# A change to a kernel

A Trainium2 kernel in raw Bass. Each change is traced through the code before it is run; then its result is given, and at the end why.

## The inputs

From the reference program:

~~~python
D_MODEL = 1024
BATCH = 1
SEQ = 256
DEPTH = 1
GLA_HEADS = 4
GLA_DK = 64
GLA_DV = 128
GLA_RANK = 16
GLA_TAU = 16.0
GLA_CHUNK = 64
MOBA_HEADS = 8
MOBA_HD = 64
MOBA_BLOCK = 256
MOBA_TOPK = 3
MOBA_QCHUNK = 64
ROPE_THETA = 10000.0
MIX_WIDTH = GLA_HEADS * GLA_DV + MOBA_HEADS * MOBA_HD
IN_SPLITS = (GLA_HEADS * GLA_DK, GLA_HEADS * GLA_DK, GLA_HEADS * GLA_DV, GLA_HEADS * GLA_DV,
             GLA_RANK, MOBA_HEADS * MOBA_HD, MOBA_HEADS * MOBA_HD, MOBA_HEADS * MOBA_HD)
IN_WIDTH = sum(IN_SPLITS)
PEER_HEADS = 8
PEER_NKEYS = 128
PEER_N = PEER_NKEYS * PEER_NKEYS
PEER_QDIM = 256
PEER_TOPK = 16
PEER_TOKCHUNK = 128
EPS = 1e-6
DEPTH_2 = 2
PLE_DIM = 256
BLOCK = 128
SB_HEADS = 8
SB_DIM = 64
SB_WIDTH = SB_HEADS * SB_DIM
HG_HEADS = 4
HG_DK = 128
HG_DV = 128
HG_QK = HG_HEADS * HG_DK
HG_V = HG_HEADS * HG_DV
HG_CHUNK = 64
AB_SPLITS = [SB_WIDTH] * 3 + [HG_QK] * 2 + [HG_V] * 2
AB_IN = sum(AB_SPLITS)
AB_OUT = SB_WIDTH + HG_V
SW_HEADS = 16
SW_KV_HEADS = 4
def setup_inputs(seed=0):
    out = dict(first_inputs(seed))
    for name, value in second_inputs(seed + 1).items():
        if name != "x":
            out[name + "_2"] = value
    return out
def setup_inputs(seed=0):
    import zlib
    import numpy as np
    out = dict(_drawn_inputs(seed))
    spreads = {}
    factors = {'gla_b_alpha': 2.838,
     'gla_out_norm_w': 4.944,
     'moba_q_norm_w': 8.0,
     'moba_k_norm_w': 8.0,
     'mix_scale': 5.554,
     'norm2_w': 25.589,
     'mix_norm_2': 3.925,
     'hg_out_norm_2': 7.07,
     'q_norm_2': 8.0,
     'k_norm_2': 8.0,
     'sinks_2': 64.0,
     'ffn_norm_2': 3.456,
     'ffn_conv_b_2': 3.612,
     'ple_norm_2': 64.0,
     'rel_bias_2': 4.992}
    for name, (base, spread) in spreads.items():
        noise = np.random.default_rng([zlib.crc32(name.encode()), seed]).standard_normal(out[name].shape)
        drawn = base * np.exp(spread * noise) if base else spread * noise
        out[name] = __import__('jax').numpy.asarray(drawn.astype(out[name].dtype))
    for name, factor in factors.items():
        out[name] = (out[name] * factor).astype(out[name].dtype)
    return out
~~~

## The kernel

This version passes the check below. Parts that the changes do not touch are left out, as marked.

~~~python
from contextlib import ExitStack
import numpy as np
import concourse.bass as bass
from concourse import mybir
F32 = mybir.dt.float32
F32R = mybir.dt.float32r
U32 = mybir.dt.uint32
ALU = mybir.AluOpType
ACT = mybir.ActivationFunctionType
AX = mybir.AxisListType.X
P = 128
D = 1024
S = 256
TT = S // P
KC = D // P
# ... lines 16 to 23 left out
FT = DFF // P
LEVELS = [1, 2, 4, 8, 16, 32]
BANK = 512
PLAN = [("vecs", 1), ("norm0_0", 2), ("norm0_1", 2), ("win", 2), ("gr", 1), ("conv", 1), ("relb", 1),
# ... lines 28 to 35 left out
        ("mix1", 4), ("about", 3), ("norm3_0", 2), ("about_last", 1), ("norm3_1", 2), ("up0", FT),
# ... lines 37 to 40 left out
        ("sw_P2", 2), ("sw_O1", 1), ("sw_O2", 1), ("sw_P3", 4), ("mix2", 2), ("sw_O3", 1), ("mix2b", 2)]
SW_UNITS = 4
PLAN += [("cout", 3), ("norm6_0", 2), ("cout_last", 1), ("norm6_1", 2), ("up1", FT),
         ("down1_0", 2), ("norm7_0", 2), ("down1_1", 2), ("pT1", 1), ("gate1_first", 1), ("norm7_1", 2), ("gate1_mid", 1),
         ("proj1_0", 2), ("gate1", 2), ("proj1_1", 2)]
J, N = {}, {}
_at = 0
for _name, _n in PLAN:
    J[_name], N[_name] = _at, _n
    _at += _n
END = {k: J[k] + N[k] for k in J}
def tile_job(name, n, t):
# ... lines 53 to 56 left out
    if name in ("wout", "about", "cout"):
# ... lines 58 to 69 left out
def shape_constants():
# ... lines 71 to 77 left out
    put("ident", np.eye(P))
# ... lines 79 to 87 left out
    pos = np.arange(S, dtype=np.float32).reshape(TT, P)
# ... lines 89 to 109 left out
def build(nc, a, out, at):
    ctx = ExitStack()
    with ctx:
        sems = {}
        def sem(name):
            if name not in sems:
                sems[name] = ctx.enter_context(nc.semaphore(name))
            return sems[name]
        def sb(name, shape, dt=F32):
            return ctx.enter_context(nc.sbuf_tensor(name, shape, dt))
        SLOT, HALF = 4096, 2048
        O_RAW, O_HI, O_LO, O_SCR, O_XN, O_X, O_T, O_PROJ, O_A, O_B, O_END = np.cumsum(
            [0, 2 * SLOT, 2 * SLOT, 2 * SLOT, 4096, TT * D, TT * D, KC * S, 7168, 4096, 4096]).tolist()
        base = -(-nc.sbuf_base // 64) * 64
        sb("arena", [P, O_END])
        def place(name, shape, col, dt=F32):
            return nc.alloc_sbuf_tensor_at(name, shape, dt, offset=base + 4 * col)
        RAW = place("weights_raw", [P, 2 * SLOT], O_RAW)
        WHI = place("weights_hi", [P, 2 * SLOT], O_HI, F32R)
        WLO = place("weights_lo", [P, 2 * SLOT], O_LO, F32R)
        ROWS = place("expert_rows", [P, 6 * SLOT], O_RAW)
        SCR = place("scratch", [P, 4096], O_SCR)
        XN = place("x_norm", [P, TT, D], O_XN)
# ... lines 133 to 138 stand in the diff
        HHI = place("hidden_hi", [P, FT, S], O_PROJ, F32R)
        HLO = place("hidden_lo", [P, FT, S], O_SCR, F32R)
        PROJ_RAW = place("ple_proj_raw", [P, HALF], O_SCR + 2048)
        PROJ_HI = place("ple_proj_hi", [P, HALF], O_PROJ, F32R)
        PROJ_LO = place("ple_proj_lo", [P, HALF], O_PROJ + 2048, F32R)
        A = place("work_a", [P, 4096], O_A)
        B = place("work_b", [P, 4096], O_B)
        PHI = place("ple_hi", [P, 2, S], O_B + 1024, F32R)
        PLO = place("ple_lo", [P, 2, S], O_B + 1536, F32R)
        C = sb("consts", [P, sum(n for _, n in at.values())])
        VEC = sb("vec_cols", [P, 72])
# ... lines 150 to 154 left out
        PS = ctx.enter_context(nc.psum_tensor("ps", [P, 8, BANK], F32))
# ... lines 156 to 158 left out
        ident, cum, suf, incl, ones = (const(n) for n in ("ident", "cum", "suf", "incl", "ones"))
# ... lines 160 to 188 left out
        W_GR = SCR[:, 2048:2048 + KC * GRANK].rearrange("p (c n) -> p c n", c=KC)
        W_ALPHA = SCR[0:GRANK, 2176:2432]
        GRT = SCR[0:GRANK, 2432:2688]
        W_GR_HI, W_GR_LO = (place(f"w_gr_{x}", [P, KC * GRANK], O_SCR + 2688 + n * KC * GRANK, F32R)
                            for n, x in enumerate(("hi", "lo")))
# ... lines 194 to 236 left out
        XP = PS[:, XP_BANK:XP_BANK + 2, :]
# ... lines 238 to 250 left out
        SQT = XN[:, :, :].rearrange("p t d -> p (t d)").rearrange("p (v t) -> p v t", v=8)
# ... lines 252 to 261 left out
        pe_done, evac_done = sem("pe_done"), sem("evac_done")
# ... lines 263 to 277 left out
        RING = 4
        UP_BODIES = FT // RING
# ... lines 280 to 284 left out
        def ffn_and_ple(l):
            off = 3 * l
            down = [(f"down{l}", n, (off + FT + n) % RING, down_w[l, n * 2 * P:(n + 1) * 2 * P].rearrange("(c p) n -> p c n", p=P))
                    for n in range(FP)]
            up = [(f"up{l}", n, (off + n) % RING, None) for n in range(FT)]
            at = off + FT + FP
            gate = [x for n in range(2)
                    for x in chunk(f"gate{l}", n, [(at + 2 * n + h) % RING for h in range(2)], a["ple_gate_2"][l], 512 * n)]
            return up + down + gate + [(f"proj{l}", 0, RING, a["ple_proj_2"][l].rearrange("(c p) n -> p c n", p=P))]
        PIECES = [x for n, c in enumerate(WIN_ORDER) for x in chunk("win", n, ((2, 3), (0, 1))[n % 2], w_in, in_cols[c])]
        PIECES += [x for n in range(2) for x in chunk("wout", n, ((0, 1), (2, 3))[n], a["w_out"][0], 512 * n)]
        PIECES += [("query", n, n % RING, cols512(a["peer_w_query"][0], 256 * n, 256)) for n in range(8)]
        PIECES += [x for n, c in enumerate(AB_ORDER) for x in chunk("ab", n, ((0, 1), (2, 3))[n % 2], ab_in, 512 * c)]
        PIECES += [x for n in range(2) for x in chunk("about", n, ((0, 1), (2, 3))[n], a["ab_w_out_2"][0], 512 * n)]
        PIECES += ffn_and_ple(0)
        PIECES += [x for n in range(3) for x in chunk("c", n, ((1, 2), (3, 0))[n % 2], c_in, 512 * C_ORDER[n])]
        PIECES += [x for n in range(2) for x in chunk("cout", n, ((3, 0), (1, 2))[n], a["c_w_out_2"][0], 512 * n)]
# ... lines 302 to 305 left out
        for name, n, h, src in PIECES:
            w = Piece()
            w.h, w.src, w.before = h, src, holder[h]
            w.cols = slice(h * HALF, (h + 1) * HALF)
            w.raw, w.hi, w.lo = (PROJ_RAW, PROJ_HI, PROJ_LO) if h == RING else (t[:, w.cols] for t in (RAW, WHI, WLO))
            uses[h] += 1
            dmas[h] += 2 if name.startswith("up") else 1
            w.count, w.landed = uses[h], 16 * dmas[h]
            if name.startswith("down"):
                w.used = (sem("down_used"), (FP - 1) * int(name[-1]) + n + 1) if n < FP - 1 else (pe_done, END[name + "_1"])
            elif name.startswith("up"):
# ... lines 317 to 319 left out
            elif name.startswith("proj"):
                w.used = (pe_done, END[name + "_1"])
# ... lines 322 to 327 left out
        def split_hi(eng, copy, name, n):
# ... lines 329 to 332 left out
            copy(w.hi[:, :], w.raw[:, :]).then_inc(hi_ready[w.h], 1)
        def split_lo(eng, name, n):
            w = pieces[name, n]
            eng.wait_ge(raw_loaded[w.h], w.landed)
            eng.wait_ge(hi_ready[w.h], w.count)
            eng.tensor_tensor(w.lo[:, :], w.raw[:, :], w.hi[:, :].bitcast(F32), ALU.subtract).then_inc(lo_ready[w.h], 1)
# ... lines 339 to 345 left out
        def _(sp):
# ... lines 347 to 383 left out
            sp.wait_ge(evac_done, END["relb"])
            sp.dma_start(bias_scratch.rearrange("h (t u) -> h t u", u=PER),
                         BROW[:, 0:PER].unsqueeze(1).broadcast_to([SWH, P, PER])).then_inc(sem("bias_written"), 16)
            sp.wait_ge(pe_done, END["gla_A"])
# ... lines 388 to 391 left out
            sp.wait_ge(evac_done, END["mb_O1"])
# ... lines 393 to 403 left out
            for p in halves(0):
                load("about", p)
            sp.wait_ge(pe_done, END["hg_L5"])
            sp.wait_ge(sem("h_bexp"), 1)
            for p in halves(1):
                load("about", p)
            def ffn_loads(l):
                def load_up(h, col):
                    src = up_w[l].rearrange("(c p) (g n) -> p c g n", p=P, g=2)
                    dst = RAW[:, h * HALF:(h + 1) * HALF].rearrange("p (c g n) -> p c g n", c=KC, g=2)
                    for g in range(2):
                        sp.dma_start(dst[:, :, g, :], src[:, :, g, bass.ds(col, P)]).then_inc(raw_loaded[h], 16)
                def peeled(n):
                    free(f"up{l}", n)
                    load_up(pieces[f"up{l}", n].h, n * P)
                for n in range(RING):
                    peeled(n)
                with sp.Fori(1, UP_BODIES) as i:
                    for q in range(RING):
                        w = pieces[f"up{l}", q]
                        sp.wait_ge(hi_ready[w.h], i + (w.count - 1))
                        sp.wait_ge(lo_ready[w.h], i + (w.count - 1))
                        load_up(w.h, i * (RING * P) + q * P)
                for n in range(RING * UP_BODIES, FT):
# ... lines 428 to 443 left out
            sp.wait_ge(pe_done, END["proj0_1"])
            sp.dma_start(BIAS, bass.AP(bias_scratch.tensor, P - 1, [[PER - 1, P], [P * PER, SWH], [1, 2 * P]])
                         ).then_inc(sem("bias_loaded"), 16)
            for p in range(4):
                load("cout", p)
# ... lines 449 to 455 left out
        def _(pool):
            def split(name, n):
                w = pieces[name, n]
                pool.wait_ge(raw_loaded[w.h], w.landed)
                pool.wait_ge(hi_ready[w.h], w.count)
                for c0 in range(0, HALF, BANK):
                    c = slice(c0, c0 + BANK)
                    ins = pool.tensor_tensor(w.lo[:, c], w.raw[:, c], w.hi[:, c].bitcast(F32), ALU.subtract)
                ins.then_inc(lo_ready[w.h], 1)
# ... lines 465 to 477 left out
            pool.wait_ge(pe_done, END["gla_T"])
# ... lines 479 to 489 left out
            def values(u, q, b, first=False):
                if not first:
# ... lines 492 to 501 left out
            def unit(u, q, first=False, second=False):
                hold("idx_ready", u + 1)
                for b in range(4):
                    if first and b < 2:
# ... lines 506 to 517 left out
                    if b > 0:
                        values(u, q, b - 1, first)
                    elif not first:
                        values(u - 1, 1 - q, 3, second)
            unit(0, 0, first=True)
            unit(1, 1, second=True)
            with pool.Fori(1, UNITS // 2) as i:
                unit(i * 2, 0)
                unit(i * 2 + 1, 1)
            values(UNITS - 1, 1, 3)
            pool.wait_ge(sem("rows_summed"), 4 * UNITS)
            for p in (2, 3, 5, 7, 9, 11, 13):
                split("ab", p)
            pool.wait_ge(sem("h_sufexp"), 1)
            chunk_keys(hKST, hSF, 512, hKK)
# ... lines 533 to 539 stand in the diff
                        pool.wait_ge(sem("silu_done"), i * RING + (FT * l + q + 1))
                        g, u = CT[:, q, 0:S], CT[:, q, S:2 * S]
                        hi = HHI[:, :, :].rearrange("p c t -> p (c t)")[:, bass.ds(i * (RING * S) + q * S, S)]
                        lo = HLO[:, :, :].rearrange("p c t -> p (c t)")[:, bass.ds(i * (RING * S) + q * S, S)]
                        pool.tensor_tensor(hi, g, u, ALU.mult).then_inc(sem("hidden_hi_ready"), 1)
                        pool.tensor_tensor(g, g, u, ALU.mult).then_inc(sem("hidden_full"), 1)
                        pool.wait_ge(sem("hidden_full"), i * RING + (FT * l + q + 1))
                        pool.wait_ge(sem("hidden_hi_ready"), i * RING + (FT * l + q + 1))
                        pool.tensor_tensor(lo, g, hi.bitcast(F32), ALU.subtract).then_inc(sem("hidden_ready"), 1)
                with pool.Fori(0, UP_BODIES) as i:
                    hidden(i, RING)
                hidden(UP_BODIES, FT % RING)
# ... lines 552 to 555 left out
                if l == 0:
# ... lines 557 to 559 left out
                    for p in range(4):
                        split("cout", p)
        @block.scalar
        def _(act):
# ... lines 564 to 573 left out
            def x_hi(j, col=None, pairs=PAIRS, jobs=(0, 1, 2, 3)):
                for n in jobs:
                    m = pairs[n]
                    act.wait_ge(pe_done, j + n + 1)
                    if col is None:
                        ins = act.copy(XHI[:, 2 * m:2 * m + 2, :], PS[:, (j + n) % 8, :].rearrange("p (c t) -> p c t", c=2))
                    for c in range(0 if col is None else 2):
                        f = 2 * m + c
                        ins = nc.scalar.activation(XHI[:, f, :], PS[:, (j + n) % 8, c * S:(c + 1) * S], ACT.Copy,
# ... lines 583 to 587 left out
            def norm_root(k, t, first, second):
                xn = XN_PLE if k in (4, 7) else XN
                root_of = 2 * norm_no[t] + t + 1
                norm_no[t] += 1
                act.wait_ge(*first)
# ... lines 593 to 607 left out
                for m in range(2):
                    cols = slice(m * BANK, (m + 1) * BANK)
# ... lines 610 to 612 left out
            def norm_hi(k, t):
                for half in range(2):
                    j = J[f"norm{k}_{t}"] + half
                    act.wait_ge(pe_done, j + 1)
                    for c in range(4):
                        f = 4 * half + c
                        col = NORM_COL[k] + f
                        ins = nc.scalar.activation(XHI[:, f, t * P:(t + 1) * P], PS[:, j % 8, c * P:(c + 1) * P], ACT.Copy,
                                                   scale=VEC[:, col:col + 1])
                    ins.then_inc(sem("norm_hi_ready"), 1)
            def split(name, n):
                split_hi(act, act.copy, name, n)
# ... lines 625 to 638 left out
            act.copy(W_GR_HI[:, :], SCR[:, 2048:2048 + KC * GRANK]).then_inc(sem("gr_hi_ready"), 1)
# ... lines 640 to 651 left out
            act.wait_ge(evac_done, END["gla_cum"])
# ... lines 653 to 655 left out
            act.wait_ge(evac_done, END["gla_dec"])
# ... lines 657 to 674 left out
            def weights_out(j, t, u=None):
                for m in range(2 * (t + 1)):
# ... lines 677 to 679 left out
                    act.copy(dst, PS[:, (j + m) % 8, :].rearrange("p (b t) -> p b t", b=4)).then_inc(evac_done, 1)
# ... lines 681 to 699 left out
            def residual_norm(k, name, between):
                sqrt_table()
                norm_root(k, 0, *(added(tile_job(name, n, 0)) for n in range(2)))
                norm_hi(k, 0)
                for piece in between:
                    split(*piece)
                norm_root(k, 1, *(added(tile_job(name, n, 1)) for n in range(2)))
                norm_hi(k, 1)
            mixed(0, "wout")
            residual_norm(1, "wout", [("query", 0), ("query", 1)])
# ... lines 710 to 724 left out
            def diag(u, b, wait=True):
# ... lines 726 to 728 left out
                for k in range(4):
                    ins = nc.scalar.activation(DIAG[:, b % 2, k, :], ident, ACT.Copy, scale=r_wt[:, b % 2, k:k + 1])
                ins.then_inc(sem("diag_ready"), 1)
            def act_unit(u, q, first=False, last=False):
                if not last:
                    gate_exp(u + 1)
                for b in range(4):
                    weights(u, q, b)
                    diag(u, b, wait=not (first and b < 2))
# ... lines 738 to 740 left out
            act_unit(0, 0, first=True)
            act_unit(1, 1)
            with act.Fori(1, UNITS // 2 - 1) as i:
# ... lines 744 to 748 left out
            act_unit(UNITS - 1, 1, last=True)
# ... lines 750 to 777 left out
            act.wait_ge(evac_done, END["ab_3"])
            nc.scalar.activation(hq, hq, ACT.Silu).then_inc(sem("h_silu"), 1)
            act.wait_ge(evac_done, END["sb_C"])
            nc.scalar.activation(Z0, Z0, ACT.Exp).then_inc(sem("sb_exp"), 1)
            nc.scalar.activation(Z1, Z1, ACT.Exp).then_inc(sem("sb_exp"), 1)
            act.wait_ge(evac_done, END["hg_B"])
            nc.scalar.activation(hT0, hBT, ACT.Exp).then_inc(sem("h_bexp"), 1)
            for n, L in enumerate(LEVELS):
                if n == 3:
                    act.wait_ge(evac_done, END["hg_suf"])
                    nc.scalar.activation(hSF, hSF, ACT.Exp).then_inc(sem("h_sufexp"), 1)
                    act.wait_ge(evac_done, END["ab_6b"])
                    nc.scalar.activation(hg, hg, ACT.Silu).then_inc(sem("h_silu"), 1)
                act.wait_ge(sem("h_rel"), n + 1)
                e = hE[n % 3].rearrange("p (b i) -> p b i", i=2 * L)
                nc.scalar.activation(e[:, :, L:2 * L], e[:, :, L:2 * L], ACT.Exp).then_inc(sem("h_relexp"), 1)
                nc.scalar.activation(e[:, :, 0:L], e[:, :, 0:L], ACT.Exp, scale=-1.0).then_inc(sem("h_relexp"), 1)
            for p in halves(0):
                split("about", p)
            mixed(1, "about")
# ... lines 798 to 805 stand in the diff
                        nc.scalar.activation(CT[:, q, 0:S], CT[:, q, 0:S], ACT.Silu).then_inc(sem("silu_done"), 1)
                    for q in range(tiles):
                        act.wait_ge(pe_done, i * RING + (j0 + q + 1))
                        for g in range(2):
                            ins = nc.scalar.activation(CT[:, q, g * S:(g + 1) * S], PS[:, (j0 + q) % 8, g * S:(g + 1) * S], ACT.Identity,
                                                       bias=CONV[:, l, bass.ds(i * RING + (3 * 2 * FT + g * FT + q), 1)],
                                                       scale=CONV[:, l, bass.ds(i * RING + (2 * 2 * FT + g * FT + q), 1)])
                        ins.then_inc(sem("tap2_done"), 1)
                        if more is None:
                            w = pieces[f"up{l}", q]
                            act.wait_ge(raw_loaded[w.h], i * 32 + (w.landed + 32))
                            act.copy(w.hi[:, :], w.raw[:, :]).then_inc(hi_ready[w.h], 1)
# ... lines 818 to 821 left out
                    silu(tiles - 1)
                    act.wait_ge(sem("hidden_ready"), i * RING + (FT * l + tiles))
                with act.Fori(0, UP_BODIES - 1) as i:
                    step(i, RING, None)
                ring = [(f"up{l}", n) for n in range(FT)] + [(f"down{l}", n) for n in range(FP)]
                step(UP_BODIES - 1, RING, ring[RING * UP_BODIES:])
                step(UP_BODIES, FT % RING, ring[RING * UP_BODIES + RING:])
                for n in range(RING, FP):
                    split(f"down{l}", n)
            def gate_sigmoid(l, n, t):
# ... lines 832 to 834 left out
                nc.scalar.activation(GATE[:, t, n * BANK:(n + 1) * BANK], PS[:, j % 8, :], ACT.Sigmoid).then_inc(evac_done, 1)
            def act_ple(l, k):
# ... lines 837 to 843 left out
                norm_root(k, 1, added(J[f"down{l}_1"]), added(J[f"down{l}_1"] + 1))
# ... lines 845 to 863 left out
            act_ffn(0, 3, "about")
# ... lines 865 to 872 left out
            for p in halves(0):
                split("cout", p)
            window_roots(1)
            for p in halves(1):
                split("cout", p)
# ... lines 878 to 880 left out
            x_hi(J["mix2"], jobs=(0, 1))
            x_hi(J["mix2b"] - 2, jobs=(2, 3))
            act_ffn(1, 6, "cout")
            act_ple(1, 7)
        @block.vector
        def _(v):
# ... lines 887 to 893 left out
            def bank(j):
                v.wait_ge(pe_done, j + 1)
                return PS[:, j % 8, :]
# ... lines 897 to 910 left out
            def transposed(j, n, dst, col=None):
                for m in range(n):
# ... lines 913 to 916 left out
                    else:
                        freed(nc.vector.tensor_tensor(d, src, bc(VEC[:, col + 2 * m:col + 2 * m + 2], S), ALU.mult), j + m)
# ... lines 919 to 928 left out
            def x_lo(j, col=None, pairs=PAIRS):
                v.wait_ge(evac_done, j)
                for n, m in enumerate(pairs):
# ... lines 932 to 937 left out
                    for c in range(0 if col is None else 2):
                        f = 2 * m + c
                        ins = nc.vector.scalar_tensor_tensor(out=XLO[:, f, :], in0=src[:, c * S:(c + 1) * S],
# ... lines 941 to 949 left out
            def norm_lo(k, t):
                v.wait_ge(evac_done, J[f"norm{k}_{t}"])
                for half in range(2):
                    j = J[f"norm{k}_{t}"] + half
# ... lines 954 to 964 left out
            def evac_cols(name, n, dst, behind=None, order=None, between={}):
                for m in range(n):
                    for t in range(TT):
                        c = order[m] if order else m
                        j = tile_job(name, m, t)
                        freed(nc.vector.tensor_copy(dst[:, t, c * BANK:(c + 1) * BANK], bank(j)), j)
                        if (m, t) in between:
                            between[m, t]()
                    if m + 2 < n and (name, m + 2) not in (("win", 3), ("win", 5)):
                        for p in {"c": halves(m + 2)[1:], "ab": halves(m + 2)[:1], "win": halves(m + 2)}[name]:
                            split_lo(v, name, p)
                    if behind and m in behind:
                        v.wait_ge(evac_done, j + 1)
                        behind[m]()
                v.wait_ge(evac_done, j + 1)
# ... lines 980 to 993 stand in the diff
                norm_rstd(t)
                v.wait_ge(sem("norm_rstd"), t + 1)
                for m in range(2):
                    cols = slice(m * BANK, (m + 1) * BANK)
                    nc.vector.tensor_scalar(XN[:, t, cols], X[:, t, cols], SS[:, 2 + t:3 + t], None, ALU.mult).then_inc(xn_ready[t], 1)
            for t in range(TT):
                split_lo(v, "win", t)
                norm_lo(0, t)
            v.wait_ge(sem("gr_hi_ready"), 1)
            nc.vector.tensor_tensor(W_GR_LO[:, :], SCR[:, 2048:2048 + KC * GRANK], W_GR_HI[:, :].bitcast(F32),
                                    ALU.subtract).then_inc(sem("gr_lo_ready"), 1)
            def early_tables():
                freed(nc.vector.tensor_copy(GRT, bank(J["gr"])[0:GRANK, 0:S]), J["gr"])
# ... lines 1007 to 1013 left out
            def head_norms(view, n, ss, rs, gain, rope=False, ready=None, waiting=None, between=None):
# ... lines 1015 to 1022 left out
                for t in range(TT):
                    x = view[:, t]
                    step(nc.vector.tensor_tensor(x, x, bc(rs[:, t * n:(t + 1) * n], HD), ALU.mult))
                    step(nc.vector.tensor_tensor(x, x, bc(gain, n, 1), ALU.mult), ready if t == TT - 1 else None)
# ... lines 1027 to 1039 left out
                    if between and t == 0:
                        between()
# ... lines 1042 to 1062 left out
            def head_norm(first_job, gates, dst, between=None):
                for t in range(TT):
                    freed(nc.vector.tensor_copy(OUTN[:, t], bank(first_job + t)), first_job + t, True)
                    step(nc.vector.tensor_tensor(SQ[:, t], OUTN[:, t], OUTN[:, t], ALU.mult), wait=(t == 1))
                    if between and t == 0:
                        between()
# ... lines 1069 to 1112 left out
            def moba_out(t):
                attended(t, J[f"mb_O{t}"], t, XN[:, t, 512:1024])
# ... lines 1115 to 1125 left out
            def last_splits():
                for p in halves(5):
                    split_lo(v, "win", p)
            def moba_keys():
                gla_sums()
                moba_qk(1, waiting=gla_scaled, between=last_splits)
# ... lines 1132 to 1155 left out
            head_norm(J["gla_O"], proj_in[:, :, 1024:1536], XN[:, :, 0:512])
            moba_out(1)
            x_lo(J["mix0"], MIX_COL[0], MIX_PAIRS[0])
            for p in halves(1):
                split_lo(v, "wout", p)
            residual_norm(1, "wout")
# ... lines 1162 to 1167 left out
            v.wait_ge(pe_done, END["norm1_0"])
            step(nc.vector.tensor_tensor(XN[:, 0], XN[:, 0], N2W, ALU.mult))
# ... lines 1170 to 1238 left out
            def tokens_to_psum(t):
                tokens, gain = (x.rearrange("p (m n) -> p m n", m=2) for x in (XN[:, t], N2W))
# ... lines 1241 to 1252 left out
            def first_dots(b):
                for k in range(4):
                    dot(0, b, k, XN[:, 0].rearrange("p (m n) -> p m n", m=2))
            def vec_unit(u, q, first=False, finish=True, start=True):
                for b in range(4):
                    if not (first and b < 2):
                        v.wait_ge(sem("gelu_done"), u * 4 + (b - 1))
                    for k in range(4):
                        n = 4 * b + k
                        if not (first and b < 2):
                            dot(u, b, k)
                        if n < 7 and finish and not first:
# ... lines 1265 to 1276 left out
            split_lo(v, "query", 4)
            query_cols(1)
            split_lo(v, "query", 5)
# ... lines 1280 to 1282 left out
            for n in range(6, 8):
                split_lo(v, "query", n)
# ... lines 1285 to 1298 left out
            vec_unit(0, 0, first=True)
            vec_unit(1, 1)
            with v.Fori(1, PH // 2) as i:
# ... lines 1302 to 1305 left out
            with v.Fori(PH // 2, UNITS // 2 - 1) as i:
# ... lines 1307 to 1315 left out
            for p in halves(0):
                split_lo(v, "ab", p)
# ... lines 1318 to 1320 left out
            hq, hf, hi, hg = (proj_ab[:, :, 1536 + 512 * n:2048 + 512 * n] for n in range(4))
# ... lines 1322 to 1330 left out
            def relative(n):
                L, bt, e, _, _ = level(n)
                ref = bt[:, :, L - 1:L].broadcast_to([P, 4 * S // (2 * L), 2 * L])
                step(nc.vector.tensor_tensor(e, bt, ref, ALU.subtract), "h_rel")
            def operands(n):
                L, _, e, qv, kv = level(n)
# ... lines 1337 to 1348 left out
            def sb_logits():
                at_add = at["before_add"][0]
                for m in range(6):
                    j = J["sb_Z"] + m
                    heads, cols = (2, S) if m < 4 else (4, P)
# ... lines 1354 to 1394 left out
            for t in range(TT):
                j = J["sb_O"] + t
                freed(nc.vector.tensor_copy(XN[:, t, 0:512], bank(j)), j)
            v.wait_ge(sem("h_bexp"), 1)
            step(nc.vector.tensor_tensor(hQB, hQT, hT0, ALU.mult), "h_qb", False)
            for t in range(TT):
                j = J["hg_D"] + t
                freed(nc.vector.tensor_tensor(AT[:, t], bank(j).rearrange("p (h n) -> p h n", h=4), bc(ident, 4, 1), ALU.mult), j, True)
# ... lines 1403 to 1412 left out
            hg_states()
            operands(4)
            mask_level(3)
            operands(5)
            mask_level(4)
            mask_level(5)
            v.sem_inc(sem("state_ready"))
            split_lo(v, "about", 0)
            v.wait_ge(sem("gates_gained"), 2 * TT)
            head_norm(J["hg_O"], hg, XN[:, :, 512:1024], lambda: split_lo(v, "about", 1))
            x_lo(J["mix1"])
# ... lines 1424 to 1430 stand in the diff
                    for q in range(tiles):
                        v.wait_ge(sem("tap2_done"), i * RING + (FT * l + q + 1))
                        for tap in (1, 0):
                            n = 2 - tap
                            if tap == 0:
                                v.wait_ge(sem("tap1_done"), i * RING + (FT * l + q + 1))
                            for g in range(2):
                                d = CT[:, q, g * S + n:(g + 1) * S]
                                ins = nc.vector.scalar_tensor_tensor(
                                    out=d, in0=PS[:, (j0 + q) % 8, g * S:(g + 1) * S - n],
                                    scalar=CONV[:, l, bass.ds(i * RING + (tap * 2 * FT + g * FT + q), 1)], in1=d,
                                    op0=ALU.mult, op1=ALU.add)
                            ins.then_inc(sem("tap1_done") if tap else evac_done, 1)
                        if more is None:
                            w = pieces[f"up{l}", q]
                            v.wait_ge(hi_ready[w.h], i + (w.count + 1))
                            nc.vector.tensor_tensor(w.lo[:, :], w.raw[:, :], w.hi[:, :].bitcast(F32),
                                                    ALU.subtract).then_inc(lo_ready[w.h], 1)
                        else:
                            split_lo(v, *more[q])
                with v.Fori(0, UP_BODIES - 1) as i:
                    conv(i, RING, None)
                ring = [(f"up{l}", n) for n in range(FT)] + [(f"down{l}", n) for n in range(FP)]
                conv(UP_BODIES - 1, RING, ring[RING * UP_BODIES:])
                conv(UP_BODIES, FT % RING, ring[RING * UP_BODIES + RING:])
                for n in range(RING, FP):
                    split_lo(v, f"down{l}", n)
            def ple_add(l, t):
                for m in range(2):
                    j = J[f"proj{l}_{t}"] + m
# ... lines 1461 to 1464 left out
            def vec_ple(l, k):
# ... lines 1466 to 1469 left out
                for m in range(2):
                    residual(J[f"down{l}_1"] + m, 1, m)
# ... lines 1472 to 1476 left out
                split_lo(v, f"gate{l}", 3)
                norm_lo(k, 1)
                ple_add(l, 0)
                if l == 0:
                    norm_rstd(0)
                    split_lo(v, "c", 1)
                    norm_lo(5, 0)
                ple_add(l, 1)
                if l == 0:
                    norm_rstd(1)
                    split_lo(v, "c", 3)
            vec_ffn(0, 3, "about")
            vec_ple(0, 4)
            def window_norm(block, t, ready=None):
# ... lines 1491 to 1498 left out
                step(nc.vector.tensor_tensor(x, x, bc(QK_GAIN[3 if block == 2 else 2], n, 1), ALU.mult), ready)
# ... lines 1500 to 1512 left out
            for p in halves(2):
                split_lo(v, "c", p)
# ... lines 1515 to 1524 left out
            first = att_no[0]
# ... lines 1526 to 1530 left out
            def window_sums(u):
                attended(first + u, None, u % 2, None, sinks=u + 1)
            def window_out(u):
                t, g = u % 2, u // 2
                attended(first + u, J[f"sw_O{u}"], t, XN[:, t, g * 512:(g + 1) * 512])
# ... lines 1536 to 1547 left out
            x_lo(J["mix2"], pairs=(0, 1))
            window_out(3)
            x_lo(J["mix2b"], pairs=(2, 3))
            vec_ffn(1, 6, "cout")
            vec_ple(1, 7)
        @block.tensor
        def _(pe):
            def bank(j):
                if j >= 8:
                    pe.wait_ge(evac_done, j - 7)
                return PS[:, j % 8, :]
            def spin(j, n, cols=S):
                b = bank(j)
                for _ in range(n):
                    pe.matmul(b[:, 0:cols], ident, C[:, 0:cols], start=True, stop=True)
            def transposes(j, blocks):
                b = bank(j)
                for n, src in enumerate(blocks):
                    ins = pe.transpose(b[:, n * P:(n + 1) * P], src, ident)
                ins.then_inc(pe_done, 1)
            def mixed_T(k, attended, recurrences):
                if k:
                    pe.wait_ge(evac_done, attended)
                for n, m in enumerate(MIX_PAIRS[k]):
                    if n == (2 if k else 0) and recurrences:
                        if k:
                            spin(J[f"mix{k}"] + n, 9)
# ... lines 1575 to 1577 left out
                    transposes(J[f"mix{k}"] + n, [XN[:, t, (2 * m + c) * P:(2 * m + c + 1) * P] for c in range(2) for t in range(TT)])
            xn_no = [0, 0]
            def norm_T(k, t):
                xn = XN_PLE if k in (4, 7) else XN
                for half in range(2):
                    xn_no[t] += 1
                    pe.wait_ge(xn_ready[t], xn_no[t])
                    transposes(J[f"norm{k}_{t}"] + half, [xn[:, t, (4 * half + c) * P:(4 * half + c + 1) * P] for c in range(4)])
            def product(o, x, w, first, last):
                pe.matmul(o, x[0], w[0], start=first, stop=False)
                pe.matmul(o, x[0], w[1], start=False, stop=False)
                return pe.matmul(o, x[1], w[0], start=False, stop=last)
            def xs(c, rows):
                return XHI[:, c, rows], XLO[:, c, rows]
            def split_weights(name, n, c):
                w = pieces[name, n]
                pe.wait_ge(lo_ready[w.h], w.count)
                return part(w.hi, c), part(w.lo, c)
            def dense_tile(name, n, t, x_ready=(None, None), between=None):
                j = tile_job(name, n, t)
                b = bank(j)
                for half in range(2):
                    if half and between:
                        between()
                    if x_ready[half] is not None:
                        pe.wait_ge(evac_done, x_ready[half])
                    hi, lo = split_weights(name, 2 * n + half, 4)
                    for c in range(4):
                        f = 4 * half + c
                        ins = product(b, xs(f, slice(t * P, (t + 1) * P)), (hi[:, c, :], lo[:, c, :]), f == 0, f == KC - 1)
                ins.then_inc(pe_done, 1)
            def normed(k, t):
                return J[f"norm{k}_{t}"] + 1, J[f"norm{k}_{t}"] + 2
# ... lines 1611 to 1617 stand in the diff
                norm_T(k, 0)
                dense_tile(name, 1, 1)
                if behind:
# ... lines 1621 to 1626 stand in the diff
            for t in range(TT):
                norm_T(0, t)
            spin(J["win"], 8, P)
            for t in range(TT):
                dense_tile("win", 0, t, normed(0, t))
            b = bank(J["gr"])
            pe.wait_ge(sem("gr_lo_ready"), 1)
            gr_hi, gr_lo = (x[:, :].rearrange("p (c n) -> p c n", c=KC) for x in (W_GR_HI, W_GR_LO))
            for c in range(KC):
                ins = product(b[0:GRANK, 0:S], (gr_hi[:, c, :], gr_lo[:, c, :]), xs(c, slice(0, S)), c == 0, c == KC - 1)
            ins.then_inc(pe_done, 1)
            pe.wait_ge(sem("conv_loaded"), 16 * 6)
            for n in range(4):
                ins = pe.transpose(bank(J["conv"])[:, n * 4 * FT:(n + 1) * 4 * FT], CROW[n][:, :], ident[0:4 * FT, 0:4 * FT])
# ... lines 1641 to 1644 left out
            pe.wait_ge(evac_done, END["gr"])
# ... lines 1646 to 1727 left out
            pe.wait_ge(evac_done, END["mb_T"])
            for t in range(TT):
                moba_logits(t)
            pe.wait_ge(evac_done, END["gla_T"])
# ... lines 1732 to 1739 left out
            spin(J["mb_O0"], 5)
# ... lines 1741 to 1744 left out
            spin(J["mix0"], 3)
            mixed_T(0, END["mb_O1"], 1)
            spin(J["wout"], 3)
# ... lines 1748 to 1751 left out
            residual_dense("wout", 1, (END["mix0"], None), subkeys, idle=2)
            spin(J["query"], 5)
            pe.wait_ge(evac_done, END["norm1_1"])
            def queries(m):
                hi, lo = split_weights("query", m, KC)
                b = bank(query_job(m))
                for q in range(2):
                    w0 = q * P
                    for c in range(KC):
                        ins = product(b[:, q * S:(q + 1) * S], (hi[:, c, w0:w0 + P], lo[:, c, w0:w0 + P]), xs(c, slice(0, S)),
                                      c == 0, c == KC - 1)
# ... lines 1763 to 1778 left out
            def sum_rows(u, t, last=False):
                for b in range(4):
                    if last and b == 2:
                        for _ in range(4):
                            for acc in accs:
                                pe.matmul(acc[:, 0:S], zeros, C[:, 0:S], start=False, stop=False, skip_group_check=True)
                    pe.wait_ge(sem("diag_ready"), u * 4 + (b + 1))
                    for k in range(4):
                        n = 4 * b + k
                        pe.wait_ge(v_loaded[n], u * 16 + 16)
                        for m in range(2):
                            ins = pe.matmul(PS[:, (J[f"peer_{t}"] + m) % 8, :], DIAG[:, b % 2, k, :],
                                            vbuf[n][:, m * BANK:(m + 1) * BANK], start=False, stop=False, skip_group_check=True)
                    ins.then_inc(sem("rows_summed"), 1)
            for t in range(TT):
# ... lines 1794 to 1796 left out
                with pe.Fori(t * PH // 2, (t + 1) * PH // 2 - t) as i:
# ... lines 1798 to 1803 left out
                for acc in accs:
                    pe.matmul(acc[:, 0:P], zeros, ident, start=False, stop=True, skip_group_check=True).then_inc(pe_done, 1)
            dense_tile("ab", 0, 0, normed(2, 0))
            norm_T(2, 1)
            spin(J["ab_0b"], 4)
# ... lines 1809 to 1811 left out
            pe.wait_ge(evac_done, END["ab_1"])
            qk_T(J["sb_T"], columns(proj_ab, 0, 8))
            dense_tile("ab", 2, 1)
            pe.wait_ge(evac_done, END["sb_T"])
            for m in range(4):
                b = bank(J["sb_Z"] + m)
                for n in range(2):
                    h = 2 * m + n
                    ins = pe.matmul(b[:, n * S:(n + 1) * S], KZT[:, h, 0:P], SQT[:, h // 2, :], start=True, stop=True)
                ins.then_inc(pe_done, 1)
            for m in range(2):
                b = bank(J["sb_Z"] + 4 + m)
                for n in range(4):
                    h = 4 * m + n
                    ins = pe.matmul(b[:, n * P:(n + 1) * P], KZT[:, h, P:S], SQT[:, h // 2, P:S], start=True, stop=True)
# ... lines 1827 to 1831 left out
            for m in range(4):
                b = bank(J["sb_C"] + m)
                pe.matmul(b, incl, SP_BANKS[m], start=True, stop=False, skip_group_check=True)
                pe.matmul(b.rearrange("p (h t) -> p h t", h=2)[:, :, P:S], ones, L1[:, 2 * m:2 * m + 2, :],
# ... lines 1836 to 1842 left out
            for m in range(2):
                b = bank(J["hg_B"] + m)
                for n in range(2):
                    for t in range(TT):
                        h = 2 * m + n
                        ins = pe.matmul(b[:, n * S + t * P:n * S + (t + 1) * P], proj_ab[:, t, 2048 + h * P:2048 + (h + 1) * P],
# ... lines 1849 to 1868 left out
            pe.wait_ge(evac_done, END["hg_T"])
            for t in range(TT):
                b = bank(J["hg_D"] + t)
                for h in range(4):
                    o = h * S + t * P
                    ins = pe.matmul(b[:, h * P:(h + 1) * P], hKT[:, o:o + P], hQT[:, o:o + P], start=True, stop=True)
                ins.then_inc(pe_done, 1)
            def level(n):
                pe.wait_ge(sem("h_lev"), 2 * n + 2)
                e = hE[n % 3]
                for t in range(TT):
                    b = bank(J[f"hg_L{n}"] + t)
                    for h in range(4):
                        o = h * S + t * P
                        ins = pe.matmul(b[:, h * P:(h + 1) * P], e[:, o:o + P], e[:, o:o + P], start=True, stop=True)
                    ins.then_inc(pe_done, 1)
            def hgrn_values(t, h):
                return proj_ab[:, t, 2560 + h * P:2560 + (h + 1) * P]
            for n, idle in enumerate((8, 0, 2)):
                spin(J[f"hg_L{n}"], idle)
                level(n)
            updates(J["hg_U"], 1, lambda c, h: KSC[:, c, h * P:(h + 1) * P], hgrn_values)
            for n, idle in ((3, 0), (4, 8), (5, 0)):
                spin(J[f"hg_L{n}"], idle)
                level(n)
            pe.wait_ge(sem("h_qb"), 1)
# ... lines 1895 to 1917 stand in the diff
                    pe.wait_ge(sem("hidden_ready"), FT * l + 2 * n + 2)
                    hi, lo = split_weights(f"down{l}", n, 2)
                    rows = slice(t * P, (t + 1) * P)
                    accs = [bank(J[f"down{l}_{t}"] + m) for m in range(2)]
                    for r in range(2):
                        c = 2 * n + r
                        for m in range(2):
                            cols = slice(m * BANK, (m + 1) * BANK)
                            ins = product(accs[m], (HHI[:, c, rows], HLO[:, c, rows]), (hi[:, r, cols], lo[:, r, cols]),
                                          c == 0, c == FT - 1)
                            if c == FT - 1:
# ... lines 1929 to 1940 left out
            def ple(l, k):
# ... lines 1942 to 1946 left out
                def proj(t):
                    hi, lo = split_weights(f"proj{l}", 0, 2)
                    pe.wait_ge(evac_done, END[f"pT{l}"])
                    rows = slice(t * P, (t + 1) * P)
                    for m in range(2):
                        cols = slice(m * BANK, (m + 1) * BANK)
                        b = bank(J[f"proj{l}_{t}"] + m)
                        for c in range(2):
                            ins = product(b, (PHI[:, c, rows], PLO[:, c, rows]), (hi[:, c, cols], lo[:, c, cols]), c == 0, c == 1)
# ... lines 1956 to 1966 left out
            spin(J["c"], 5)
# ... lines 1968 to 1976 left out
            def window_logits(u):
                t, g = u % 2, u // 2
                pe.wait_ge(evac_done, END[f"sw_Q{g}"])
# ... lines 1980 to 1987 left out
            def window_mixed(g, j):
                pe.wait_ge(evac_done, END[f"sw_O{2 * g + 1}"])
                qk_T(j, columns_of_tiles(4 * g))
            def columns_of_tiles(c0):
                return [lambda t, c=c: XN[:, t, c * P:(c + 1) * P] for c in range(c0, c0 + 4)]
# ... lines 1993 to 1995 left out
            spin(J["sw_Q1"], 7)
            window_queries(1)
            window_logits(1)
            spin(J["sw_P0"], 3)
            window_T(0)
            spin(J["sw_O0"], 3)
            window_out(0)
            window_logits(2)
            spin(J["sw_P1"], 1)
            window_T(1)
            window_logits(3)
            spin(J["sw_P2"], 1)
            window_T(2)
            window_out(1)
            window_out(2)
# ... lines 2011 to 2017 stand in the diff
        'mix_scale', 'w_out', 'norm2_w', 'peer_w_query', 'peer_subkeys', 'peer_u', 'peer_v', 'p_2', 'mix_norm_2',
        'ab_w_in_2', 'hg_out_norm_2', 'ab_w_out_2', 'c_w_in_2', 'q_norm_2', 'k_norm_2', 'sinks_2',
        'rel_bias_2', 'c_w_out_2', 'ffn_norm_2', 'ffn_up_2', 'ffn_conv_2', 'ffn_conv_b_2', 'ffn_down_2',
        'ple_norm_2', 'ple_gate_2', 'ple_proj_2']
def kernel(**inputs):
    import numpy as _np
    import concourse.bacc as _bacc
    from concourse.bass_utils import run_bass_kernel_spmd as _run
    nc = _bacc.Bacc("TRN2", target_bir_lowering=False, num_devices=1)
    small, at, levels, onehot, outside = shape_constants()
    arrays, aps = {}, {}
# ... lines 2029 to 2033 left out
    out = nc.dram_tensor("out_0", (1, S, D), F32, kind="ExternalOutput").ap()
# ... lines 2035 to 2037 left out
~~~

## The check

Each version is built for the chip and then run in the instruction-level simulator with its race detector on. The run must end, and the outputs must be finite and agree with the reference within bounds. A version can fail by a data race, a semaphore race, a deadlock, NaN or inf, wrong values, a read of memory that it has not written, or a refusal by the build. The simulator fills memory that was never written with NaN and refuses most reads of bytes that still belong to an earlier tile.

## Change 1, to the kernel above

~~~diff
--- before.py
+++ after.py
@@ -133,6 +133,7 @@
         X = place("x_res", [P, TT, D], O_X)
         T = place("work_t", [P, KC * S], O_T)
         XHI = place("x_normT_hi", [P, KC, S], O_T, F32R)
+        UP_TOKENS = XN[:, 0, :]
         XN_PLE = place("x_norm_ple", [P, TT, D], O_SCR)
         XLO = place("x_normT_lo", [P, KC, S], O_B + 2048, F32R)
         PROJ = place("proj", [P, 7168], O_PROJ)
@@ -533,7 +534,7 @@
             pool.wait_ge(sem("h_silu"), 2)
             gated_gain(HG_GAIN, proj_ab[:, :, 3072:3584])
             for l in range(2):
-                for n in range(RING):
+                for n in range(2, RING):
                     split(f"up{l}", n)
                 def hidden(i, tiles):
                     for q in range(tiles):
@@ -798,8 +799,17 @@
             def act_ffn(l, k, name):
                 j0 = J[f"up{l}"]
                 residual_norm(k, name, [(f"up{l}", 0), (f"up{l}", 1)])
-                for n in range(2, RING):
-                    split(f"up{l}", n)
+                def up_copy(n):
+                    p, t = n % 2, n // 2
+                    act.wait_ge(sem("up_tokens_done"), 4 * l + n + 1)
+                    act.copy(UP_TOKENS[:, (2 * p + t) * S:(2 * p + t + 1) * S],
+                             PS[:, (j0 + RING + n) % 8, 0:S]).then_inc(sem("up_copied"), 1)
+                up_copy(0)
+                split(f"up{l}", 2)
+                up_copy(1)
+                up_copy(2)
+                split(f"up{l}", 3)
+                up_copy(3)
                 def step(i, tiles, more):
                     def silu(q):
                         act.wait_ge(evac_done, i * RING + (j0 + q + 1))
@@ -980,14 +990,18 @@
             def residual(j, t, m):
                 d = X[:, t, m * BANK:(m + 1) * BANK]
                 freed(nc.vector.tensor_tensor(d, bank(j), d, ALU.add), j)
-            def residual_norm(k, name):
+            def residual_norm(k, name, behind=None, last=None):
                 for n in range(2):
                     residual(tile_job(name, n, 0), 0, n)
                 norm_rstd(0)
                 residual(tile_job(name, 0, 1), 1, 0)
                 norm_lo(k, 0)
+                if behind:
+                    split_lo(v, *behind)
                 residual(tile_job(name, 1, 1), 1, 1)
                 norm_rstd(1)
+                if last:
+                    split_lo(v, *last)
             step(nc.vector.memset(SS[:, 95:96], EPS), "eps_ready")
             freed(nc.vector.tensor_copy(VEC[:, :], bank(J["vecs"])[:, 0:72]), J["vecs"], wait=True)
             for t in range(TT):
@@ -1424,7 +1438,7 @@
             for p in halves(1):
                 split_lo(v, "about", p)
             def vec_ffn(l, k, name):
-                residual_norm(k, name)
+                residual_norm(k, name, (f"up{l}", 0), (f"up{l}", 1))
                 norm_lo(k, 1)
                 j0 = J[f"up{l}"]
                 def conv(i, tiles, more):
@@ -1611,7 +1625,7 @@
             def dense_chunk(name, n):
                 for t in range(TT):
                     dense_tile(name, n, t)
-            def residual_dense(name, k, ready, behind=None, between=None, idle=5):
+            def residual_dense(name, k, ready, behind=None, between=None, behind_norm=None, idle=0):
                 dense_tile(name, 0, 0, ready, between)
                 dense_tile(name, 1, 0)
                 dense_tile(name, 0, 1)
@@ -1621,6 +1635,8 @@
                     behind()
                 spin(J[f"norm{k}_1"], idle)
                 norm_T(k, 1)
+                if behind_norm:
+                    behind_norm()
             pe.wait_ge(sem("ident_loaded"), 16)
             pe.wait_ge(sem("vec_loaded"), 16 * 6)
             pe.transpose(PS[:, J["vecs"], 0:72], VROW[0:72, :], ident[0:72, 0:72]).then_inc(pe_done, 1)
@@ -1895,23 +1911,45 @@
             outputs(J["hg_O"], 1, hgrn_values, lambda t, h, par: hQB[:, h * S + t * P + par * CH:h * S + t * P + (par + 1) * CH])
             mixed_T(1, END["sb_O"], 2)
             spin(J["about"], 3)
-            residual_dense("about", 3, (END["mix1"], None))
+            def up_tokens(l, p, t):
+                hi, lo = split_weights(f"up{l}", p, KC)
+                b = bank(J[f"up{l}"] + RING + 2 * t + p)
+                pe.wait_ge(evac_done, END[f"norm{(3, 6)[l]}_{t}"])
+                for c in range(KC):
+                    ins = product(b[:, 0:S], xs(c, slice(t * P, (t + 1) * P)), (hi[:, c, :], lo[:, c, :]),
+                                  c == 0, c == KC - 1)
+                ins.then_inc(sem("up_tokens_done"), 1)
+            def up_columns(l, p):
+                b = bank(J[f"up{l}"] + p)
+                pe.wait_ge(sem("up_copied"), 4 * l + 3 + p)
+                for g in range(2):
+                    for t in range(TT):
+                        o = (2 * p + t) * S + g * P
+                        ins = pe.transpose(b[:, g * S + t * P:g * S + (t + 1) * P], UP_TOKENS[:, o:o + P], ident)
+                ins.then_inc(pe_done, 1)
+            residual_dense("about", 3, (END["mix1"], None), lambda: up_tokens(0, 0, 0), behind_norm=lambda: up_tokens(0, 1, 0))
             def ffn(l, k, ple):
-                spin(J[f"up{l}"], 5)
-                pe.wait_ge(evac_done, END[f"norm{k}_1"])
                 j0 = J[f"up{l}"]
-                def up_tiles(i, tiles):
-                    for q in range(tiles):
+                def up_tiles(i, tiles, first=0, inside=None):
+                    for q in range(first, tiles):
                         w = pieces[f"up{l}", q]
                         pe.wait_ge(lo_ready[w.h], i + w.count)
                         hi, lo = (part(t, KC).rearrange("p c (g n) -> p c g n", g=2) for t in (w.hi, w.lo))
                         pe.wait_ge(evac_done, i * RING + (j0 + q - RING + 1))
                         for g in range(2):
+                            if g and inside and q == first:
+                                inside()
                             for c in range(KC):
                                 ins = product(PS[:, (j0 + q) % 8, g * S:(g + 1) * S], (hi[:, c, g, :], lo[:, c, g, :]),
                                               xs(c, slice(0, S)), c == 0, c == KC - 1)
                         ins.then_inc(pe_done, 1)
-                with pe.Fori(0, UP_BODIES) as i:
+                def turned():
+                    for p in range(2):
+                        up_columns(l, p)
+                for p in range(2):
+                    up_tokens(l, p, 1)
+                up_tiles(0, RING, 2, turned)
+                with pe.Fori(1, UP_BODIES) as i:
                     up_tiles(i, RING)
                 up_tiles(UP_BODIES, FT % RING)
                 def down_tile(n, t):
@@ -2011,7 +2049,8 @@
             window_T(3)
             window_mixed(0, J["mix2"])
             window_out(3)
-            residual_dense("cout", 6, (END["mix2"], END["mix2b"]), between=lambda: window_mixed(1, J["mix2b"]))
+            residual_dense("cout", 6, (END["mix2"], END["mix2b"]), lambda: up_tokens(1, 0, 0),
+                           lambda: window_mixed(1, J["mix2b"]), lambda: up_tokens(1, 1, 0))
             ffn(1, 6, 7)
             ple(1, 7)
 _INS = ['x', 'norm1_w', 'w_in', 'gla_w_alpha', 'gla_b_alpha', 'gla_out_norm_w', 'moba_q_norm_w', 'moba_k_norm_w',
~~~

### Trace

1. Hunks in order.
- `UP_TOKENS = XN[:, 0, :]`: F32 view, [128, 1024], token tile 0 of XN.
- Pool: lo splits of `up` pieces 0 and 1 are dropped; 2 and 3 stay.
- ACT: `up_copy(n)` waits `up_tokens_done`, copies bank (j0+4+n)%8 columns 0:256 into UP_TOKENS, increments `up_copied`.
- Vector `residual_norm`: optional `split_lo` after `norm_lo(k, 0)` and after `norm_rstd(1)`; `vec_ffn` passes up0 and up1.
- PE `residual_dense`: new `behind_norm`, default `idle` 5 becomes 0.
- PE: `up_tokens`, `up_columns`; the first ring trip is peeled with order tile 2 (g=0), transposes for tiles 0 and 1, tile 2 (g=1), tile 3; the `norm{k}_1` wait and the spin leave `ffn`.
- `cout` call gets the same hooks with l=1.

2. Job numbers. PLAN gives about(3), norm3_0(2), about_last(1), norm3_1(2), up0. With j0 = J["up0"]: norm3_1 = j0-2, j0-1; about_last = j0-3; norm3_0 = j0-5, j0-4; about = j0-8..j0-6. `cout` has the same layout.

3. Banks of `up_tokens`. The job is j0+4+2t+p, so n = 2t+p, matching `p, t = n % 2, n // 2`. PE order is (p0,t0), (p1,t0), (p0,t1), (p1,t1): `up_tokens_done` 1..4, equal to n+1. `bank(j0+4+n)` waits `evac_done >= j0-3+n`.
- n=0: wait j0-3, jobs through j0-4 evacuated; bank (j0-4)%8 is norm3_0's second bank. The extra wait END["norm3_0"] = j0-3 is the same value.
- n=1: wait j0-2, about_last evacuated by `residual(tile_job(name, 1, 1), 1, 1)`.
- n=2: wait j0-1, then END["norm3_1"] = j0. n=3: wait j0.
Each bank's previous job is evacuated first.

4. Shapes. `part(w.hi, KC)` is [128, 8, 256], so the moving operand is `hi[:, c, :]` with 256 columns (g n). The stationary `xs(c, tile t)` is 128×128. The output is [tokens, 256] into `b[:, 0:S]`. All operands are F32R, as in `dense_tile`, and the output fits one bank.

5. UP_TOKENS layout. The copy writes columns (2p+t)·256, up to 1024, inside D. `up_columns` reads o = (2p+t)·256 + g·128 and writes `b[:, g*S + t*P]`: features on partitions, tokens along g·S, the layout `conv` reads. The waits are p=0: `up_copied >= 3` (n=0 and n=2), p=1: 4 (n=1 and n=3). With l=1 these become 7 and 8, consistent with four increments per layer.

6. Does `up_copy(0)` overwrite XN[:, 0] while it is still read? Its last reader is `norm_T(k, 0)`. ACT's `norm_hi(k, 0)` waited `pe_done >= j+1` for both halves before the copy in program order. Copies to tile 0 do not touch XN[:, 1], read by `norm_T(k, 1)`. Earlier readers (`mixed_T`, `window_mixed`) precede on the same `pe_done` chain. Closed by `norm_hi`'s wait.

7. Deadlock in the prologue? `up_tokens(l,0,0)` needs `lo_ready` of up0. Vector splits it after `norm_lo(k, 0)` and needs `hi_ready`, which ACT gives in `between` after `norm_hi(k, 0)`; that needs only `norm_T(k,0)`, already issued. `up_tokens(l,1,0)` follows `norm_T(k,1)`, which needs `xn_ready[1]` from ACT's `norm_root(k,1)`, fed by vector's `norm_rstd(1)`; the split of up1 comes after it and needs ACT's split, done earlier. `norm_lo(k, 1)` then follows. No cycle. The raw loads' `free` waits are left out, but ACT's hi splits of up0 and up1 sit where they stood.

8. Split counts. Each slot still receives one `lo_ready` per piece: 0 and 1 from vector, 2 and 3 from Pool. `split_lo` waits `raw_loaded` and `hi_ready`. The loop waits `i + w.count` keep their values.

9. Meaning of `pe_done` in the peeled trip. Increments arrive: `up_columns(0)` gives j0+1, `up_columns(1)` j0+2, tile 2 gives j0+3 after g=1, tile 3 j0+4. ACT's wait j0+q+1 therefore still matches bank (j0+q)%8. Tile 2's g=0 group closes before the transposes, which target other banks: j0 and j0+1 against j0+2. `bank(j0+p)` waits j0-7+p, long met.

10. Ring slot reuse. Pieces 0 and 1 are last read by `up_tokens(l, p, 1)`. ACT overwrites hi of piece q's slot after `pe_done >= j0+q+1`; that increment sits on the last transpose of `up_columns`, which waited `up_copied`, which waited `up_tokens_done`. Vector's lo rewrite waits `tap2_done` and `hi_ready`. Ordered by that chain.

11. Which banks does the `up` loop use? It writes `PS[:, (j0 + q) % 8]` with q in 0..3 on every trip, and waits `evac_done >= i*4 + j0+q-3`. So banks j0..j0+3 only; banks j0+4..j0+7 are free during the loop, and the borrowed banks are not overwritten there. For i=0, q=2 the wait is j0-1; XLO for both tiles is covered by the earlier wait for j0 in `up_tokens(l,0,1)`, which replaces the removed wait. Tile 2's bank held job j0-6, evacuated.

12. Later writers of banks j0+4..j0+7. The `down` accumulators use `bank(J[down]+m)`, waiting `evac_done` values reached through `conv`, which follows `tap2_done`, which ACT issues after all copies. PE itself waited `up_copied >= 4l+4`, so every copy had completed before PE proceeded.

13. Bank conflicts on the copies. `up_copy(n)` reads its bank after `up_tokens_done`; vector's `norm_lo(k,1)` reads banks j0-2 and j0-1, and PE writes those only after j0. Copy 0 runs after `norm_hi(k,1)` on bank j0-4, whose vector reader finished before PE wrote it. The Trainium skill's page PSUM — Partial Sum Buffer states that two engines on one bank and quadrant collide; no such pair is left unordered.

14. ACT against ACT: does evacuation by vector imply ACT's `norm_hi` read of the same bank finished? `norm_lo` computes lo from XHI; its `norm_hi_ready` wait is among the lines left out.

15. ACT cycle? `up_copy(1)` needs PE past up1's lo; `up_copy(2)` needs `evac_done >= j0` from `norm_lo(k,1)`, which needs `norm_hi(k,1)`, done. `split(up, 3)` precedes `up_copy(3)`; PE's tile 2 needs Pool's lo of piece 2, which needs ACT's split 2, issued before copy 1. No cycle.

16. Semaphore waits. `up_tokens_done` and `up_copied` each have one incrementing engine, in order. `lo_ready` of slots 0 and 1 changes incrementer, but each increment is gated by `hi_ready` of the same count. Later writers of XN[:, 0] come after PE jobs following the transposes. `idle=0` makes `spin` only a wait; `wout` passes `idle=2` itself. The positional arguments of the `cout` call map to behind, between, behind_norm correctly.

17. Weighing. Indices, counts and bank waits agree for both layers. The riskiest new access is ACT's write into XN[:, 0] and its read by the transposes, closed by `norm_hi`'s `pe_done` wait and by `pe.wait_ge(sem("up_copied"), 4 * l + 3 + p)`. The forecast is a pass.

Verdict before the run: it passes the check (chance of passing: 80 in 100).

### Result

The version passed the check. It also gave the right result on a Trainium2 chip.

## Why change 1 passed

A near version failed with a data race:

~~~text
PsumBankConflict: PSUM bank conflict (core 0): PE WRITE(ps) and the earlier Activation READ(ps) both use PSUM bank 6, partitions 0-31, and nothing orders them: the earlier instruction is Activation instruction #830 and engine PE is only synchronized with Activation instructions through #829.
Prior Instruction I-2229 : ACT TensorCopy wait:S[up_tokens_done]>=1 out=[dt.float32@x_norm_54_set:[[2048, 128], [1, 256]]] in=[dt.float32@ps_set+3072:[[4096, 128], [1, 256]]]  update:S[up_copied]++1
[cut]
~~~

From that version to this one:

~~~diff
--- before.py
+++ after.py
@@ -804,5 +804,5 @@
                     act.wait_ge(sem("up_tokens_done"), 4 * l + n + 1)
                     act.copy(UP_TOKENS[:, (2 * p + t) * S:(2 * p + t + 1) * S],
-                             PS[:, (j0 + RING + p) % 8, t * S:(t + 1) * S]).then_inc(sem("up_copied"), 1)
+                             PS[:, (j0 + RING + n) % 8, 0:S]).then_inc(sem("up_copied"), 1)
                 up_copy(0)
                 split(f"up{l}", 2)
@@ -1914,8 +1914,8 @@
             def up_tokens(l, p, t):
                 hi, lo = split_weights(f"up{l}", p, KC)
-                b = bank(J[f"up{l}"] + RING + p)
+                b = bank(J[f"up{l}"] + RING + 2 * t + p)
                 pe.wait_ge(evac_done, END[f"norm{(3, 6)[l]}_{t}"])
                 for c in range(KC):
-                    ins = product(b[:, t * S:(t + 1) * S], xs(c, slice(t * P, (t + 1) * P)), (hi[:, c, :], lo[:, c, :]),
+                    ins = product(b[:, 0:S], xs(c, slice(t * P, (t + 1) * P)), (hi[:, c, :], lo[:, c, :]),
                                   c == 0, c == KC - 1)
                 ins.then_inc(sem("up_tokens_done"), 1)
~~~

The fragile place is the set of four borrowed PSUM banks. `up_tokens_done` only lets ACT start a copy; PE waits on the copies' own semaphore only at `pe.wait_ge(sem("up_copied"), 4 * l + 3 + p)`, which comes after all four `up_tokens` calls. So no `up_tokens` may write a bank that an earlier `up_copy` reads. `bank(J[f"up{l}"] + RING + 2 * t + p)` keeps that: four calls, four banks.

The near version used `RING + p`, so t=0 and t=1 shared a bank in columns `t * S:(t + 1) * S`. The message names the copy with `wait:S[up_tokens_done]>=1`, which is `up_copy(0)` at l=0, reading `ps_set+3072`, that is 6 × 512, bank 6. The PE write is not printed; it is likely `up_tokens(0, 0, 1)`, writing columns 256:512 of that bank after waiting only on `lo_ready` and `evac_done`, which say nothing of that copy.

The rule comes from the Trainium skill's page PSUM — Partial Sum Buffer, and the message agrees: two engines on one bank and quadrant collide even at disjoint columns, so the guard goes by bank. On a chip that page gives an error status and wrong reads; not run for the near version.

The trace in hindsight. Steps 3 and 13 decided it: job j0+4+2t+p gives each `up_tokens` call its own bank, the line the near version lacked, and steps 5 and 12 tied later reuse to `up_copied`. One detail of step 16 is false: `lo_ready` changes incrementer on slots 0 and 1 only at l=0; at l=1, `off = 3 * l` and `(off + n) % RING` put pieces 0 and 1 in slots 3 and 0. The argument stands, since the waits go by `w.h` and `w.count`. Step 7 (the `free` waits) and step 14 (the `norm_hi_ready` wait) rested on left-out lines. Step 3's reading of `evac_done` as a count of jobs in order rested on `freed`, step 4's [128, 8, 256] on `part`, step 6 on `norm_root`'s body, step 12 on the `down` call order, all unprinted. The run settles these doubts: no race or deadlock was reported, and the chip run gave the right result.

To carry over. When a change parks several matmul results in PSUM for ACT to copy out, list the bank of each and check that no later matmul writes a bank before PE has waited, directly or through a chain of other engines' waits, for the copy that reads it. Disjoint columns of one bank do not keep the two engines apart.
